# A change to a kernel

A Trainium2 kernel in raw Bass. Each change is traced through the code before it is run; then its result is given, and at the end why.

## The inputs

From the reference program:

~~~python
D_MODEL = 1024
BATCH = 1
SEQ = 1024
DEPTH = 2
DEC_BATCH = 8
DEC_SEQ = 1
PAST_LEN = 4096
PAGE_SIZE = 128
N_META = 16
N_A_LAYERS = DEPTH // 2
N_B_LAYERS = DEPTH - N_A_LAYERS
POOL_WINDOWS = (2, 4, 8, 16)
N_POOL_GROUPS = len(POOL_WINDOWS)
POOL_GROUP = D_MODEL // N_POOL_GROUPS
POOL_HIST = max(POOL_WINDOWS) - 1
N_HEADS = 8
QK_NOPE = 128
QK_ROPE = 64
V_HEAD = 128
Q_LORA = 384
KV_LORA = 256
ROPE_THETA = 10000.0
D_FF = -(-8 * D_MODEL // (3 * 256)) * 256
ALPHA = (2 * DEPTH) ** 0.25
BETA = (8 * DEPTH) ** -0.25
Q_BLOCK = 128
LN_EPS = 1e-5
RMS_EPS = 1e-6
SM_SCALE = (QK_NOPE + QK_ROPE) ** -0.5
kernel_name = "yoco_pool_mla_decoder_step"
_drawn_inputs = setup_inputs
def setup_inputs(seed: int = 0) -> dict:
    key = jax.random.key(seed)
    ks = jax.random.split(key, 24)
    n_pages = PAST_LEN // PAGE_SIZE
    n_used = DEC_BATCH * n_pages
    n_pool_pages = n_used + n_used // 4
    def nrm(k, shape, scale):
        return jax.random.normal(k, shape, jnp.float32) * scale
    page_table = jax.random.permutation(ks[5], n_pool_pages)[:n_used].reshape(DEC_BATCH, n_pages).astype(jnp.int32)
    return {
        'x_prompt': nrm(ks[0], (BATCH, SEQ, D_MODEL), 1.0),
        'x_sample': nrm(ks[1], (DEC_BATCH, DEC_SEQ, D_MODEL), 1.0),
        'state_pool': nrm(ks[2], (N_A_LAYERS, DEC_BATCH, POOL_HIST, D_MODEL), 1.0),
        'cache_ckv': nrm(ks[3], (n_pool_pages, PAGE_SIZE, KV_LORA), 1.0),
        'cache_kpe': nrm(ks[4], (n_pool_pages, PAGE_SIZE, QK_ROPE), 1.0),
        'page_table': page_table,
        'meta_tokens': nrm(ks[6], (N_META, D_MODEL), 1.0),
        'ln_g': 1.0 + nrm(ks[7], (DEPTH, 2, D_MODEL), 0.01),
        'ln_b': nrm(ks[8], (DEPTH, 2, D_MODEL), 0.01),
        'pool_w': nrm(ks[9], (N_A_LAYERS, N_POOL_GROUPS, POOL_GROUP, POOL_GROUP), POOL_GROUP ** -0.5 * BETA),
        'pool_scale': 1.0 + nrm(ks[10], (N_A_LAYERS, D_MODEL), 0.1),
        'w_gate': nrm(ks[11], (DEPTH, D_MODEL, D_FF), D_MODEL ** -0.5),
        'w_up': nrm(ks[12], (DEPTH, D_MODEL, D_FF), D_MODEL ** -0.5),
        'w_down': nrm(ks[13], (DEPTH, D_FF, D_MODEL), D_FF ** -0.5 * BETA),
        'wq_a': nrm(ks[14], (N_B_LAYERS, D_MODEL, Q_LORA), D_MODEL ** -0.5),
        'q_norm': 1.0 + nrm(ks[15], (N_B_LAYERS, Q_LORA), 0.01),
        'wq_b': nrm(ks[16], (N_B_LAYERS, Q_LORA, N_HEADS * (QK_NOPE + QK_ROPE)), Q_LORA ** -0.5),
        'wo': nrm(ks[17], (N_B_LAYERS, N_HEADS * V_HEAD, D_MODEL), (N_HEADS * V_HEAD) ** -0.5 * BETA),
        'wkv_a': nrm(ks[18], (D_MODEL, KV_LORA + QK_ROPE), D_MODEL ** -0.5),
        'kv_norm': 1.0 + nrm(ks[19], (KV_LORA,), 0.01),
        'wkv_b': nrm(ks[20], (KV_LORA, N_HEADS, QK_NOPE + V_HEAD), KV_LORA ** -0.5),
    }
def setup_inputs(seed=0):
    import zlib
    import numpy as np
    out = dict(_drawn_inputs(seed))
    spreads = {}
    factors = {'cache_ckv': 5.899,
     'cache_kpe': 8.0,
     'ln_g': 2.744,
     'ln_b': 2.685,
     'q_norm': 8.0,
     'kv_norm': 5.781}
    for name, (base, spread) in spreads.items():
        noise = np.random.default_rng([zlib.crc32(name.encode()), seed]).standard_normal(out[name].shape)
        drawn = base * np.exp(spread * noise) if base else spread * noise
        out[name] = __import__('jax').numpy.asarray(drawn.astype(out[name].dtype))
    for name, factor in factors.items():
        out[name] = (out[name] * factor).astype(out[name].dtype)
    return out
~~~

## The kernel

This version passes the check below. Parts that the changes do not touch are left out, as marked.

~~~python
from contextlib import ExitStack
import numpy as np
import concourse.bass as bass
from concourse import mybir
from concourse.alu_op_type import AluOpType as ALU
F32 = mybir.dt.float32
F32R = mybir.dt.float32r
I32 = mybir.dt.int32
ACT = mybir.ActivationFunctionType
AX = mybir.AxisListType
P = 128
BANK = 512
# ... lines 13 to 17 left out
DEPTH = 2
ALPHA = float((2 * DEPTH) ** 0.25)
# ... lines 20 to 25 left out
        self.at, n = {}, 0
# ... lines 27 to 61 left out
    nt = ns + nm
# ... lines 63 to 85 left out
    tiles = seq // P
# ... lines 87 to 98 left out
PARTS = 3
class Sems:
    STAGES = ("mix", "ffn0", "att", "ffn1")
    def __init__(self, ctx, nc, tiles, steps):
# ... lines 103 to 107 left out
        ffn = dict(every, unit_done=2 * rows * steps, unit_taken=2 * rows * steps, steps=2 * steps - 2, x_scaled=rows)
# ... lines 109 to 113 left out
    def shared(self, name):
        stage, _, rest = name.partition("_")
        if stage not in self.STAGES:
            return name, 0
        before = self.STAGES[:self.STAGES.index(stage)]
        return rest, sum(self.totals[b].get(rest, 0) for b in before)
    def __getitem__(self, name):
        name, _ = self.shared(name)
# ... lines 122 to 124 left out
    def at(self, name, n):
        return self[name], self.shared(name)[1] + n
class Chain:
    def __init__(self, eng, sem, base=0):
        self.eng, self.sem, self.base, self.n = eng, sem, base, 0
# ... lines 130 to 135 left out
def hi_part(act, hi, src, scale=1.0):
    return act.activation(hi, src, ACT.Copy, scale=scale)
def lo_part(dve, lo, src, hi, scale=None):
    if scale is None:
        return dve.tensor_tensor(lo, src, hi.bitcast(F32), ALU.subtract)
    return dve.scalar_tensor_tensor(out=lo, in0=src, scalar=scale, in1=hi.bitcast(F32),
                                    op0=ALU.mult, op1=ALU.subtract)
def product(pe, out, still, moving, start, stop):
    pe.matmul(out, still[0], moving[0], start=start, stop=False)
    pe.matmul(out, still[0], moving[1], start=False, stop=False)
    return pe.matmul(out, still[1], moving[0], start=False, stop=stop)
def product_tail(pe, out, still, moving, start, stop):
    pe.matmul(out, still, moving[0], start=start, stop=False)
    return pe.matmul(out, still, moving[1], start=False, stop=stop)
# ... lines 150 to 164 left out
def rows_of(k, t, nt):
    return k.x_main[:, t, :] if t < k.tiles else k.x_tail[0:nt, :]
def unit_bank(u):
    return UNIT_BANKS[u % 3]
def pe_unit_free(pe, k, ph, u):
    if not isinstance(u, int) or u >= 3:
        pe.wait_ge(*k.s.at(ph + "_unit_taken", u - 2))
def dve_add_unit(dve, k, ph, u, t, e, nt, scaled, chain):
    s = k.s
    dve.wait_ge(*s.at(ph + "_unit_done", u + 1))
    row = rows_of(k, t, nt)[:, e * BANK:(e + 1) * BANK]
    ps = k.ps[:, unit_bank(2 * t + e), :]
# ... lines 177 to 180 left out
    if t < k.tiles:
        add(ps).then_inc(s[ph + "_unit_taken"], 1)
        return
    chain.link(add(ps[0:nt]))
    dve.tensor_tensor(row, row, ps[LO:LO + nt], ALU.add).then_inc(s[ph + "_unit_taken"], 1)
def dve_row_stats(dve, k, ph, t, nt, chain, taken):
    s, n = k.s, (P if t < k.tiles else nt)
    row = rows_of(k, t, nt)
    dve.wait_ge(*s.at(ph + "_unit_taken", taken))
    st = k.stats[:, t % 2]
    for e in range(2):
        ins = dve.bn_stats(st[0:n, e, :], row[:, e * BANK:(e + 1) * BANK])
# ... lines 193 to 197 left out
def act_root(act, k, ph, t, nt):
    n = P if t < k.tiles else nt
    act.wait_ge(*k.s.at(ph + "_stats", t + 1))
    act.activation(k.root[0:n, t:t + 1], k.mean_var[0:n, t, 1:2], ACT.Sqrt, bias=k.ln_eps[0:n, 0:1],
                   scale=1.0).then_inc(k.s[ph + "_root"], 1)
def newton_rsqrt(dve, r, root, var_eps, tmp, chain):
    chain.link(dve.reciprocal(r, root))
    chain.link(dve.tensor_scalar(tmp, var_eps, r, r, ALU.mult, ALU.mult))
    chain.link(dve.tensor_scalar(tmp, tmp, -0.5, 1.5, ALU.mult, ALU.add))
    chain.link(dve.tensor_scalar(r, r, tmp, None, ALU.mult))
def dve_row_scale(dve, k, ph, t, nt, chain):
# ... lines 209 to 212 left out
    newton_rsqrt(dve, k.scale[0:n, col], k.root[0:n, col], k.var_eps[0:n, col], k.newton[0:n, col], chain)
    dve.tensor_scalar(k.shift[0:n, col], k.mean_var[0:n, t, 0:1], k.scale[0:n, col], -1.0,
                      ALU.mult, ALU.mult).then_inc(k.s[ph + "_scale"], 1)
def act_normalise(act, k, ph, t, nt):
    n = P if t < k.tiles else nt
    row = rows_of(k, t, nt)
    act.wait_ge(*k.s.at(ph + "_scale", t + 1))
    act.activation(row, row, ACT.Identity, bias=k.shift[0:n, t:t + 1],
                   scale=k.scale[0:n, t:t + 1]).then_inc(k.s[ph + "_normed"], 1)
def pool_gain_bias(pool, k, ph, t, nt):
    n = P if t < k.tiles else nt
    row = rows_of(k, t, nt)
    if t == 0:
        pool.wait_ge(*k.s.at(ph + "_gain_in", 32))
    pool.wait_ge(*k.s.at(ph + "_normed", t + 1))
    pool.tensor_tensor(row, row, k.gain[0:n, :], ALU.mult).then_inc(k.s[ph + "_gained"], 1)
    pool.wait_ge(*k.s.at(ph + "_gained", t + 1))
    pool.tensor_tensor(row, row, k.bias[0:n, :], ALU.add).then_inc(k.s[ph + "_rows"], 1)
def sp_load_gain(sp, k, ph, layer, which):
# ... lines 232 to 267 stand in the diff
            cols = slice(k.seq, k.seq + nt)
            yield 2 * t, src, k.xt_hi[:, :, cols], k.xt_lo[:, :, cols]
def act_turned_hi(act, k, ph, t, nt):
    for n, src, hi, _ in turned_parts(k, ph, t, nt):
        act.wait_ge(*k.s.at(ph + "_turned", n + 1))
        hi_part(act, hi, src).then_inc(k.s[ph + "_turned_hi"], 1)
def dve_turned_lo(dve, k, ph, t, nt):
    for n, src, hi, lo in turned_parts(k, ph, t, nt):
        dve.wait_ge(*k.s.at(ph + "_turned_hi", n + 1))
        lo_part(dve, lo, src, hi).then_inc(k.s[ph + "_turned_lo"], 1)
def pe_norm_stage(pe, k, ph, nt, units, turn, between=None):
    for step in range(k.tiles + 4):
# ... lines 280 to 285 left out
def act_norm_stage(act, k, ph, nt, turn, extra=None):
    for step in range(k.tiles + 4):
# ... lines 288 to 295 left out
def dve_norm_stage(dve, k, ph, nt, turn, scaled, unit0=0, extra=None):
    chain = Chain(dve, *k.s.at(ph + "_norm_steps", 0))
    for step in range(k.tiles + 5):
# ... lines 299 to 312 left out
def mixer_sp(sp, k):
    s = k.s
    nt = k.ns + k.nm
# ... lines 316 to 330 left out
    sp_load_gain(sp, k, "mix", 0, 0)
# ... lines 332 to 334 left out
    k.n_stored += 3
def mixer_fold_gain(eng, k):
    chain = Chain(eng, k.s["pool_fold_steps"])
    eng.wait_ge(k.s["pool_w_in"], 32)
    for h in range(2):
        ins = eng.tensor_tensor(k.pool_raw[:, h:k.kc:2, :], k.pool_raw[:, h:k.kc:2, :],
                                k.pool_gain[:, :].rearrange("p (g e) -> p g e", g=4), ALU.mult)
        chain.link(ins)
# ... lines 343 to 355 stand in the diff
    pe.wait_ge(s["kept_in"], 16)
    pe.wait_ge(s["bands_in"], 16)
    pe.wait_ge(s["tail_in"], 32)
    def pool_half(t, half):
        n = 2 * t + half
        if half == 0 and t < k.tiles:
            pe.wait_ge(s["x_in%d" % t], 16)
        if half == 0 and t == k.tiles:
            pe.wait_ge(s["hist_in"], 16 * (k.ns + 1))
        if n >= 2:
            pe.wait_ge(s["pooled_lo"], n - 1)
        for j in range(4):
            kc = 4 * half + j
            g, cols = kc // 2, slice(kc * P, (kc + 1) * P)
# ... lines 370 to 381 left out
    def unit(t, e):
# ... lines 383 to 385 left out
        pe.wait_ge(s["pooled_lo"], 2 * t + 1 + e)
        pe_unit_free(pe, k, "mix", u)
        for g in (2 * e, 2 * e + 1):
            cols = slice((g % 2) * 256, (g % 2 + 1) * 256)
            for h in range(2):
                kc = 2 * g + h
                w = (k.pool_hi[:, kc, :], k.pool_lo[:, kc, :])
                if t < k.tiles:
                    mm = product(pe, k.ps[:, unit_bank(u), cols],
                                 (k.pooled_hi[:, t % 2, kc, :], k.pooled_lo[:, t % 2, kc, :]), w, h == 0, h == 1)
                else:
                    mm = product_tail(pe, k.ps[0:LO + nt, unit_bank(u), cols], k.pooled_tail[:, kc, 0:LO + nt],
# ... lines 398 to 407 left out
def pooled_parts(k, t, half):
    nt = k.ns + k.nm
    if t < k.tiles:
        src = k.ps[:, POOLED_BANKS[half], :].rearrange("p (j n) -> p j n", j=4)
        return (src, k.pooled_hi[:, t % 2, 4 * half:4 * half + 4, :], k.pooled_lo[:, t % 2, 4 * half:4 * half + 4, :])
    src = k.ps[:, POOLED_BANKS[half], 0:4 * nt].rearrange("p (j n) -> p j n", j=4)
    return (src, k.pooled_tail[:, 4 * half:4 * half + 4, 0:nt], k.pooled_tail[:, 4 * half:4 * half + 4, LO:LO + nt])
def mixer_act(act, k):
    s = k.s
    def pooled(t):
        for half in range(2):
# ... lines 419 to 421 left out
            src, hi, _ = pooled_parts(k, t, half)
            hi_part(act, hi, src).then_inc(s["pooled_hi"], 1)
    pooled(0)
    for n in range(2):
        act.wait_ge(s["pool_fold_steps"], 2)
        hi_part(act, k.pool_hi[:, 4 * n:4 * n + 4, :], k.pool_raw[:, 4 * n:4 * n + 4, :]).then_inc(s["pool_w_hi"], 1)
    weights = first_weights(k, act, 0, True)
    def extra(step):
        if step < k.tiles:
            pooled(step + 1)
        weights(step)
    act_norm_stage(act, k, "mix", k.ns + k.nm, True, extra)
def mixer_dve(dve, k):
    s = k.s
    def pooled(t):
        for half in range(2):
            dve.wait_ge(s["pooled_hi"], 2 * t + half + 1)
            src, hi, lo = pooled_parts(k, t, half)
            lo_part(dve, lo, src, hi).then_inc(s["pooled_lo"], 1)
# ... lines 441 to 444 left out
    for n in range(2):
        dve.wait_ge(s["pool_w_hi"], n + 1)
        lo_part(dve, k.pool_lo[:, 4 * n:4 * n + 4, :], k.pool_raw[:, 4 * n:4 * n + 4, :],
                k.pool_hi[:, 4 * n:4 * n + 4, :]).then_inc(s["pool_w_lo"], 1)
    weights = first_weights(k, dve, 0, False)
    def extra(step):
        if step < k.tiles:
            pooled(step + 1)
        weights(step)
    dve_norm_stage(dve, k, "mix", k.ns + k.nm, True, True, extra=extra)
def mixer_pool(pool, k):
    pool.wait_ge(k.s["block_ready"], 4)
    pool.memset(k.q_all, 0.0).then_inc(k.s["pads"], 1)
# ... lines 458 to 463 stand in the diff
        self.steps = k.ff // (2 * P)
        self.x_ph = ("mix", "att")[layer]
    def name(self, name):
        return self.ph + "_" + name
    def s(self, name):
        return self.k.s[self.name(name)]
    def part(self, p):
        width = -(-(self.k.seq + self.nt) // (2 * PARTS)) * 2
        return p * width, min((p + 1) * width, self.k.seq + self.nt)
    def pieces(self, p):
        a, b = self.part(p)
        if b <= self.k.seq:
            return [(0, 0, b - a, a)]
        return [(0, 0, self.k.seq - a, a), (1, self.k.seq - a, b - a, 0)]
    def h_view(self, par, part, slot, piece):
        where, a, b, at = piece
# ... lines 480 to 488 stand in the diff
            body(2 * j + 1, 1)
            body(2 * j + 2, 0)
        for st in range(self.steps - 2, self.steps):
            body(st, st % 2)
        last()
    def raw(self, i):
        return self.k.raw[:, i % 3, :]
    def wgu(self, st, c_slot, m, part):
        if self.layer == 1 and isinstance(st, int) and st == 0 and c_slot == 0:
            return self.k.wgu_first[:, m, part]
        return self.k.wgu[:, c_slot, m, part]
# ... lines 500 to 503 left out
    def sp(self, sp):
        k = self.k
        def tile(st, i, src):
            if self.layer == 0 and isinstance(st, int) and st == 0:
# ... lines 508 to 511 left out
            if not (isinstance(st, int) and 6 * st + i < 3):
                sp.wait_ge(*self.k.s.at(self.name("w_lo"), 6 * st + i - 2))
            sp.dma_start(src[0], src[1]).then_inc(self.s("raw_in%d" % (i % 3)), 16)
        def gate_up(c, m, i):
            w = (k.w_gate, k.w_up)[m]
            return (self.raw(i).rearrange("p (c n) -> p c n", c=k.kc),
                    w[self.layer].rearrange("(c p) f -> p c f", p=P)[:, :, bass.ts(c, P)])
        def down(c, i):
            return self.raw(i), k.w_down[self.layer][bass.ts(c, P), :]
        def body(st, par):
            if isinstance(st, int) and st == 0:
                plan = [("g", 0), ("g", 1), ("g", 2)]
            elif isinstance(st, int) and st == self.steps - 1:
# ... lines 525 to 527 left out
            for n, (kind, c) in enumerate(plan):
                for m in range(2):
                    i = 2 * n + m
                    tile(st, i, gate_up(c, m, i) if kind == "g" else down(c + m, i))
        self.steps_of(sp, body, lambda: sp_load_gain(sp, k, self.ph, self.layer, 1))
    def latent_products(self, pe):
# ... lines 534 to 536 left out
        return between if self.layer == 0 else None
    def latent_weights(self, eng, step, act):
        if self.layer == 0 and step == 3:
            for n in range(4):
                latent_split(eng, self.k, n, act)
    def split_tile(self, eng, st, i, hi, lo, act):
        if act:
            eng.wait_ge(*self.k.s.at(self.name("raw_in%d" % (i % 3)), 16 * (2 * st + i // 3 + 1)))
            hi_part(eng, hi, self.raw(i)).then_inc(self.s("w_hi"), 1)
        else:
            eng.wait_ge(*self.k.s.at(self.name("w_hi"), 6 * st + i + 1))
# ... lines 548 to 554 stand in the diff
    def split_down(self, eng, st, i, group, act):
        if act and not (isinstance(group, int) and group < 1):
            eng.wait_ge(*self.k.s.at(self.name("unit_done"), 18 * group))
# ... lines 558 to 579 stand in the diff
        if not (isinstance(st, int) and st == 0 and g < 2):
            pe.wait_ge(*self.k.s.at(self.name("h_mul"), 2 * PARTS * st + g - 1))
# ... lines 582 to 593 stand in the diff
            if t == 0:
                pe.wait_ge(*self.k.s.at(self.name("h_lo"), 2 * (PARTS + 1) * (group + 1)))
                pe.wait_ge(*self.k.s.at(self.name("w_lo"), 6 * group + 10 if not (isinstance(group, int) and group == self.steps - 1)
                           else 6 * self.steps))
            for e in range(2):
                u = 18 * group + 2 * t + e
                pe_unit_free(pe, k, self.ph, u)
                out = ps[:, unit_bank(2 * t + e), :]
                cols = slice(e * BANK, (e + 1) * BANK)
                for c in range(2):
                    w = (k.wd[:, 0, c, cols], k.wd[:, 1, c, cols])
                    if t < k.tiles:
                        rows = slice(t * P, (t + 1) * P)
                        mm = product(pe, out, (k.h[:, par, 0, c, rows], k.h[:, par, 1, c, rows]), w, c == 0, c == 1)
                    else:
# ... lines 609 to 618 stand in the diff
                down(st - 1, 1 - par, t)
# ... lines 620 to 683 stand in the diff
            if isinstance(st, int) and st == 1 or not isinstance(st, int):
                dve.wait_ge(*self.k.s.at(self.name("x_scaled"), k.tiles + 1))
            for t in range(k.tiles + 1):
                for e in range(2):
                    dve_add_unit(dve, k, self.ph, 18 * (st - 1) + 2 * t + e, t, e, nt, False, chain)
        def last():
            self.split_down(dve, self.steps - 1, 4, self.steps - 1, False)
            dve_norm_stage(dve, k, self.ph, nt, self.layer == 0, False, unit0=18 * (self.steps - 1),
# ... lines 692 to 703 left out
    for slot in range(3):
# ... lines 705 to 710 left out
def latent_sp(sp, k):
    s = k.s
    sp.wait_ge(*s.at("ffn0_w_lo", 6 * k.ffn[0].steps))
# ... lines 714 to 726 left out
    for t in range(k.tiles + 1):
        sp.wait_ge(s["lat_ready"], t + 1)
        row = k.lat_row[:, t % 3, :]
        if t < k.tiles:
            at = slice(k.nm + t * P, k.nm + (t + 1) * P)
            sp.dma_start(k.ckv_prompt[0, at, :], row[:, 0:k.rank]).then_inc(s["lat_out%d" % (t % 3)], 16)
            sp.dma_start(k.kpe_prompt[0, at, :], row[:, k.rank:k.rank + k.rope]).then_inc(s["lat_out%d" % (t % 3)], 16)
        else:
            ns, nt = k.ns, k.ns + k.nm
            sp.dma_start(k.ckv_prompt[0, 0:k.nm, :], row[ns:nt, 0:k.rank]).then_inc(s["lat_out%d" % (t % 3)], 16)
            sp.dma_start(k.kpe_prompt[0, 0:k.nm, :], row[ns:nt, k.rank:k.rank + k.rope]).then_inc(s["lat_out%d" % (t % 3)], 16)
            sp.dma_start(k.ckv_sample[:, 0, :], row[0:ns, 0:k.rank]).then_inc(s["lat_out%d" % (t % 3)], 16)
            sp.dma_start(k.kpe_sample[:, 0, :], row[0:ns, k.rank:k.rank + k.rope]).then_inc(s["lat_out%d" % (t % 3)], 16)
def lat_outs(k, slot):
    return sum(4 if t == k.tiles else 2 for t in range(k.tiles + 1) if t % 3 == slot)
def latent_split(eng, k, n, act):
    s = k.s
    hi, lo = k.lat_w(n)
    if act:
        if n == 0:
            eng.wait_ge(*s.at("ffn0_gu_done", 2 * PARTS * k.ffn[0].steps))
# ... lines 748 to 750 left out
        hi_part(eng, hi, k.lat_raw(n)).then_inc(s["lat_w_hi"], 1)
    else:
        eng.wait_ge(s["lat_w_hi"], n + 1)
        lo_part(eng, lo, k.lat_raw(n), hi).then_inc(s["lat_w_lo"], 1)
def latent_unit(pe, k, u):
    s, nt, half = k.s, k.ns + k.nm, k.tiles + 1
    t, w = u % half, latent_width(k, u)
    if u == 0:
        pe.wait_ge(*s.at("ffn0_unit_taken", 18 * k.ffn[0].steps))
# ... lines 760 to 766 left out
    for kc in range(k.kc):
# ... lines 768 to 778 left out
    s, nt = k.s, k.ns + k.nm
# ... lines 780 to 790 left out
    for step in range(2, latent_tasks(k) + 3):
# ... lines 792 to 796 left out
    half, nt = k.tiles + 1, k.ns + k.nm
    t, b0 = u % half, LAT_BLOCKS * (u // half)
    n = P if t < k.tiles else nt
    ps = k.ps[:, u % 4, 0:LAT_BLOCKS * n].rearrange("p (b n) -> p b n", b=LAT_BLOCKS)
# ... lines 801 to 805 left out
def latent_act(act, k):
    s, nt, half = k.s, k.ns + k.nm, k.tiles + 1
    for step in range(latent_tasks(k) + 3):
# ... lines 809 to 812 left out
        if u < latent_tasks(k):
# ... lines 814 to 824 left out
            act.activation(k.lat_root[0:n, u:u + 1], k.lat_ss[0:n, u:u + 1], ACT.Sqrt, bias=k.rms_eps[0:n, 0:1],
                           scale=1.0 / rms).then_inc(s["lat_root"], 1)
            if u == 4:
                latent_split(act, k, 4, True)
        if step >= 3:
# ... lines 830 to 834 left out
            hi_part(act, hi, src).then_inc(s["lat_hi"], 1)
def latent_dve(dve, k):
    s, nt, half = k.s, k.ns + k.nm, k.tiles + 1
# ... lines 838 to 841 left out
        ps = k.ps[:, unit_bank(u), 0:w]
# ... lines 843 to 874 left out
    def lo(u):
        dve.wait_ge(s["lat_hi"], u + 1)
        src, hi, lo, sample = latent_parts(k, u)
        if sample is not None:
            dve.tensor_copy(sample[1], sample[0])
        lo_part(dve, lo, src, hi).then_inc(s["lat_lo"], 1)
    for step in range(latent_tasks(k) + 4):
# ... lines 882 to 892 left out
def latent_pool(pool, k):
    pool.wait_ge(*k.s.at("ffn0_unit_done", 18 * k.ffn[0].steps))
    end = k.nm + k.seq
    for part in range(2):
        pool.memset(k.lat[:, part, 0:LAT_BLOCKS, end:k.keys].bitcast(F32), 0.0).then_inc(k.s["lat_pads"], 1)
def values_slot(h):
    return h % 3
PROLOGUE = [("qp", 0, 0, 0), ("qp", 0, 1, 1), ("qn", 0, 0, 2), ("kn", 0, 0, 3), ("v", 0, 0, 4), ("qn", 0, 1, 6),
# ... lines 901 to 917 left out
def unit_numbers(k):
    order = [u[:3] for u in PROLOGUE]
# ... lines 920 to 938 left out
    for place, (b, slot) in enumerate(fill):
# ... lines 940 to 949 left out
def heads_sp(sp, k):
# ... lines 951 to 957 left out
    def load_rotary(j):
        for h in range(2):
            first = k.head_q * (2 * j + h) + P
# ... lines 961 to 988 left out
def split_own(eng, k, h, act):
    s = k.s
    for n, (raw, parts) in enumerate(((k.wn_raw(h), k.wn), (k.wk_raw(h), k.wk))):
        if act:
# ... lines 993 to 997 left out
            hi_part(eng, parts[:, 0], raw).then_inc(s["own_w_hi"], 1)
        else:
            eng.wait_ge(s["own_w_hi"], 2 * h + n + 1)
            lo_part(eng, parts[:, 1], raw, parts[:, 0]).then_inc(s["own_w_lo"], 1)
def split_rotary(eng, k, j, act):
    s = k.s
    if act:
# ... lines 1005 to 1007 left out
        hi_part(eng, k.wr[:, 0], k.wr_raw(j)).then_inc(s["wr_hi"], 1)
    else:
        eng.wait_ge(s["wr_hi"], j + 1)
        lo_part(eng, k.wr[:, 1], k.wr_raw(j), k.wr[:, 0]).then_inc(s["wr_lo"], 1)
def split_values(eng, k, j, act):
    s = k.s
    if act:
# ... lines 1015 to 1017 left out
        hi_part(eng, k.wv[:, 0], k.wv_raw).then_inc(s["wv_hi"], 1)
    else:
        eng.wait_ge(s["wv_hi"], j + 1)
        lo_part(eng, k.wv[:, 1], k.wv_raw, k.wv[:, 0]).then_inc(s["wv_lo"], 1)
# ... lines 1022 to 1045 left out
def heads_pe(pe, k):
# ... lines 1047 to 1139 left out
    def scores(h, i):
# ... lines 1141 to 1168 left out
        pieces, w = score_pieces(k, i)
# ... lines 1170 to 1190 left out
        for place, (b, slot) in enumerate(fills[f]):
# ... lines 1192 to 1211 left out
        for n, (b, slot) in enumerate(slots):
# ... lines 1213 to 1243 left out
def heads_act(act, k):
    s = k.s
    def unit(u):
# ... lines 1247 to 1256 left out
        if kind == "v":
            for src, hi, _ in values_parts(k, h, t, bank):
                hi_part(act, hi, src).then_inc(s["v_hi"], 1)
            return
        src, hi, _ = unit_out(k, kind, h, t, bank)
        hi_part(act, hi, src, k.sm_scale if kind == "qn" else 1.0).then_inc(s["hd_unit_hi"], 1)
    def rotary_query(h):
# ... lines 1264 to 1266 left out
        for t in range(2):
# ... lines 1268 to 1270 left out
            hi_part(act, k.qp[rows, half, cols], k.rotated[rows, t, :]).then_inc(s["qp_hi"], 1)
    def sample_queries(j):
# ... lines 1273 to 1277 left out
        act.activation(k.key_w.rearrange("p m n -> p (m n)"), k.ps[:, 2, :], ACT.Copy).then_inc(s["sq_copied"], 1)
    def exp(m):
        i = m % 8
        pieces, w = score_pieces(k, i)
# ... lines 1282 to 1288 left out
    def turned(m, f):
# ... lines 1290 to 1296 left out
        for place, slot, count in runs_of(fills[f]):
            src, hi, _ = turned_view(k, g, m, place, slot, count)
            hi_part(act, hi, src).then_inc(s["pt_hi"], 1)
    def out(g):
        h, gp = g // 4, g % 4
        act.wait_ge(s["pv_done"], g + 1)
        act.activation(k.ot[:, h, gp * 256:(gp + 1) * 256], k.ps[:, 7, 0:256], ACT.Copy).then_inc(s["o_copied"], 1)
# ... lines 1304 to 1341 left out
    src = k.ps[:, 5 + g % 2, place * P:(place + count) * P].rearrange("p (b n) -> p b n", b=count)
    return src, k.pt[:, 0, slot:slot + count, cols], k.pt[:, 1, slot:slot + count, cols]
def heads_dve(dve, k):
    s = k.s
    def unit(u):
        kind, h, t, bank = u
        number = k.unit_no[u[:3]]
        if kind == "qp":
# ... lines 1350 to 1355 left out
            dve.tensor_tensor(rotated, k.ps[:, bank, :], k.rope_cols[:, 0, cols], ALU.mult).then_inc(s["hd_unit_lo"], 1)
            dve.tensor_tensor(k.swapped[t], k.swapped[t], k.rope_cols[:, 1, cols], ALU.mult).then_inc(s["qp_steps"], 1)
# ... lines 1358 to 1361 left out
        if kind == "v":
# ... lines 1363 to 1365 left out
            for n, (src, hi, lo) in enumerate(parts):
                lo_part(dve, lo, src, hi).then_inc(s["v_lo"], 1)
# ... lines 1368 to 1370 left out
        src, hi, lo = unit_out(k, kind, h, t, bank)
        dve.wait_ge(s["hd_unit_hi"], operands_before(number))
        lo_part(dve, lo, src, hi, k.sm_scale if kind == "qn" else None).then_inc(s["hd_unit_lo"], 1)
    def operands_before(number):
        return sum(v <= number for u, v in k.unit_no.items() if u[0] in ("qn", "kn"))
    def rotary_query(h):
        half = h % 2
        rows, others = slice(64 * half, 64 * half + 64), slice(64 - 64 * half, 128 - 64 * half)
        for t in range(2):
            cols = slice(t * BANK, (t + 1) * BANK)
            dve.wait_ge(s["qp_hi"], 2 * h + t + 1)
            lo_part(dve, k.qp[others, half, cols], k.rotated[rows, t, :], k.qp[rows, half, cols]).then_inc(s["qp_lo"], 1)
    def sample_queries(j):
        dve.wait_ge(s["sq_copied"], 5 * j + 4)
        src = k.ps[:, 7, 256:272].rearrange("p (h b) -> p h b", h=2)
        dve.tensor_scalar(k.sq_nope, src, k.sm_scale, None, ALU.mult).then_inc(s["sq_taken"], 1)
        o = KEPT.at["rope_sample"][0]
        cos, sin = k.kept[:, o:o + 1], k.kept[:, o + 1:o + 2]
        dve.tensor_scalar(k.sq_swapped, k.sq_swapped, sin, k.sm_scale, ALU.mult, ALU.mult).then_inc(s["sq_steps"], 1)
        dve.tensor_scalar(k.sq_rotated, k.ps[:, 7, 272:280], cos, k.sm_scale, ALU.mult, ALU.mult).then_inc(s["sq_steps"], 1)
# ... lines 1391 to 1399 left out
    def row_max(m):
        i = m % 8
        pieces, w = score_pieces(k, i)
# ... lines 1403 to 1411 left out
    def normalise(m):
        pieces, w = score_pieces(k, m % 8)
# ... lines 1414 to 1417 left out
        dve.tensor_scalar(p, p, k.row_inv[:, m % 2:m % 2 + 1], None, ALU.mult).then_inc(s["p_ready"], 1)
    def turned(m, f):
# ... lines 1420 to 1424 left out
        for place, slot, count in runs_of(fills[f]):
            src, hi, lo = turned_view(k, g, m, place, slot, count)
            lo_part(dve, lo, src, hi).then_inc(s["pt_lo"], 1)
# ... lines 1428 to 1465 left out
def heads_pool(pool, k):
    pool.wait_ge(k.s["lat_unit_done"], latent_tasks(k))
    for part in range(2):
        pool.memset(k.pt[:, part, EXTRA_SLOT, 0:P].bitcast(F32), 0.0).then_inc(k.s["extra_zero"], 1)
        for slot in range(3):
            pool.memset(k.v[:, part, slot, 0, :].bitcast(F32), 0.0).then_inc(k.s["extra_zero"], 1)
# ... lines 1472 to 1501 left out
def split_outputs(k, eng, b, c, act):
# ... lines 1503 to 1507 left out
    if act:
        if h == 0:
            eng.wait_ge(k.s["dpv_done"], 7 * CHUNKS)
        hi_part(eng, k.xt_hi[:, h, 0:k.seq], k.ot[:, h, :]).then_inc(k.s["o_hi"], 1)
    else:
# ... lines 1513 to 1515 left out
        lo_part(eng, k.xt_lo[:, h, 0:k.seq], k.ot[:, h, :], k.xt_hi[:, h, 0:k.seq]).then_inc(k.s["o_lo"], 1)
# ... lines 1517 to 1520 left out
    for slot in range(3):
# ... lines 1522 to 1532 left out
def decode_pool(pool, k):
# ... lines 1534 to 1536 left out
    def load(u):
        if u >= 4:
            pool.wait_ge(s["dc_lo"], u - 3)
        row = k.block_now[:, u % 4:u % 4 + 1]
        pool.tensor_copy(row, k.block[:, u:u + 1]).then_inc(s["block_copied"], 1)
        pool.wait_ge(s["block_copied"], u + 1)
        for src, dst in ((ckv, k.cache_raw(u % 4)[:, 0:1024]), (kpe, k.cache_raw(u % 4)[:, 1024:1280])):
# ... lines 1544 to 1568 left out
def decode_pe(pe, k):
# ... lines 1570 to 1583 left out
    def scores(b, c):
# ... lines 1585 to 1591 left out
        for m in range(3):
            pe.wait_ge(s["kt_lo"], 3 * u + m + 1)
            _, hi, lo = key_part(k, c, m)
# ... lines 1595 to 1597 left out
            else:
                for par in range(2):
                    part = out.rearrange("p (m a n) -> p m a n", m=2, a=2)[:, :, par, :]
# ... lines 1601 to 1606 left out
        slot = vb % 2
# ... lines 1608 to 1688 left out
def decode_act(act, k):
    s = k.s
    def step(b, par, c, keys, sc, va):
        def key_hi(m):
# ... lines 1693 to 1696 left out
            src, hi, _ = key_part(k, c, m)
            hi_part(act, hi, src).then_inc(s["kt_hi"], 1)
# ... lines 1699 to 1709 left out
        if c == 0 and keys:
            if b:
                act.wait_ge(s["kt_used"], 3 * CHUNKS * b)
            hi_part(act, k.band_q[:, :, BAND_HI:BAND_HI + 8], k.q_of(b)).then_inc(s["band_hi"], 1)
        if c == 0 and softmax_of(b):
            act.wait_ge(s["kt_used"], 3 * CHUNKS * b)
            act.activation(k.scores_s, k.ps[0:64, SCORE_BANK, :], ACT.Copy).then_inc(s["ds_steps"], 1)
# ... lines 1717 to 1737 left out
def decode_dve(dve, k):
    s = k.s
    def step(b, par, c, keys, sc, va):
        def key_lo(m):
            dve.wait_ge(s["kt_hi"], 3 * (CHUNKS * b + c) + m + 1)
            src, hi, lo = key_part(k, c, m)
            lo_part(dve, lo, src, hi).then_inc(s["kt_lo"], 1)
        if c == LAG and output_of(b):
# ... lines 1746 to 1758 left out
            dve.tensor_scalar(rows, rows, k.sum_inv, None, ALU.mult).then_inc(s["out_norm"], 1)
# ... lines 1760 to 1786 left out
        if c == 1 and softmax_of(b):
            dve.wait_ge(s["small"], 1 + 3 * (b - 1) + 2)
            dve.tensor_scalar(k.neg_m, k.ps[0:64, SMALL_BANK, 64:65], -1.0, None, ALU.mult).then_inc(s["neg_taken"], 1)
# ... lines 1790 to 1801 left out
        if keys:
            dve.wait_ge(s["dc_hi"], CHUNKS * b + c + 1)
            lo_part(dve, k.values[:, par, c, :, 256:512], k.cache_raw(c % 4)[:, 0:1024].rearrange("p (i e) -> p i e", i=4),
                    k.values[:, par, c, :, 0:256]).then_inc(s["dc_lo"], 1)
        split_outputs(k, dve, b, c, False)
    decode_steps(step)
def samples_operand(dve, k):
    s = k.s
    dve.wait_ge(s["tail_out"], 1)
    src = k.ps[:, TAIL_BANK, 0:64].rearrange("p (h b) -> p h b", h=k.heads)
    dve.tensor_copy(k.xt_tail[:, :, 0:k.ns], src).then_inc(s["o_tail"], 1)
    dve.wait_ge(s["o_tail"], 1)
    lo_part(dve, k.xt_tail[:, :, LO:LO + k.ns], src, k.xt_tail[:, :, 0:k.ns]).then_inc(s["o_tail"], 1)
# ... lines 1815 to 1827 left out
def project_split(eng, k, act):
    s = k.s
    for c in range(k.heads):
        if act:
            eng.wait_ge(s["wo_in%d" % (c % 3)], 16 * (c // 3 + 1))
            hi_part(eng, k.wo[:, 0, c, :], k.raw[:, c % 3, :]).then_inc(s["wo_hi"], 1)
        else:
            eng.wait_ge(s["wo_hi"], c + 1)
            lo_part(eng, k.wo[:, 1, c, :], k.raw[:, c % 3, :], k.wo[:, 0, c, :]).then_inc(s["wo_lo"], 1)
def project_pe(pe, k):
    s, ns = k.s, k.ns
    def units(t):
        for e in range(2):
# ... lines 1841 to 1856 left out
            mm.then_inc(s["att_unit_done"], 1)
# ... lines 1858 to 1862 left out
def project_dve(dve, k):
    weights = first_weights(k, dve, 1, False)
# ... lines 1865 to 1871 left out
def trunk(nc, k):
    k.ns, k.nm = k.x_sample.shape[0], k.meta_tokens.shape[0]
    k.seq, k.d = k.x_prompt.shape[1:]
    k.tiles, k.kc = k.seq // P, k.d // P
# ... lines 1876 to 1881 left out
    nt = k.ns + k.nm
    k.n_stored = 0
    with ExitStack() as ctx:
# ... lines 1885 to 1890 left out
        k.ps = ctx.enter_context(nc.psum_tensor("ps", [P, 8, BANK], F32))
# ... lines 1892 to 1905 left out
        k.pooled_hi, k.pooled_lo = cut(split, XT + 8192, 2, k.kc, P), cut(split, XT + 10240, 2, k.kc, P)
# ... lines 1907 to 1912 left out
        k.silu, k.hidden = cut(plain, TMP, 2, BANK), cut(plain, TMP + 1024, 2, BANK)
# ... lines 1914 to 1926 left out
        k.root, k.var_eps, k.scale, k.shift, k.newton = (cut(plain, M2 + 42 + 9 * i, k.tiles + 1) for i in range(5))
# ... lines 1928 to 1950 left out
        at = [0]
# ... lines 1952 to 1980 left out
        at[0] = 0
        k.values, k.key_t, k.band_q, k.prob_t = take(2, CHUNKS, 4, 512), take(2, 1280), take(4, BAND), take(4, P)
        assert at[0] <= R_SIZE
        at = [GB]
# ... lines 1985 to 2009 left out
        ffn = k.ffn = [Ffn(k, 0, nt), Ffn(k, 1, k.ns)]
        block = ctx.enter_context(nc.Block())
        @block.sync
        def _(sp):
# ... lines 2014 to 2024 left out
        def _(pe):
# ... lines 2026 to 2033 left out
        def _(act):
# ... lines 2035 to 2044 left out
        def _(dve):
# ... lines 2046 to 2054 left out
        def _(pool):
# ... lines 2056 to 2066 left out
def shapes_and_constants(a):
# ... lines 2068 to 2076 left out
    scale = (nope + rope) ** -0.5
# ... lines 2078 to 2101 left out
~~~

## The check

Each version is built for the chip and then run in the instruction-level simulator with its race detector on. The run must end, and the outputs must be finite and agree with the reference within bounds. A version can fail by a data race, a semaphore race, a deadlock, NaN or inf, wrong values, a read of memory that it has not written, or a refusal by the build. The simulator fills memory that was never written with NaN and refuses most reads of bytes that still belong to an earlier tile.

## Change 1, to the kernel above

~~~diff
--- before.py
+++ after.py
@@ -232,36 +232,54 @@
     sp.dma_start(k.gain[:, :], k.ln_g[layer, which, :].partition_broadcast(P)).then_inc(k.s[ph + "_gain_in"], 16)
     sp.dma_start(k.bias[:, :], k.ln_b[layer, which, :].partition_broadcast(P)).then_inc(k.s[ph + "_gain_in"], 16)
 TURN_BANKS = 3
-def turn_bank(k, t, b):
-    if t >= k.tiles - 1:
-        return 7 if t == k.tiles else 2 + b
-    return (2 * t + b) % TURN_BANKS
+def turn_bank(k, ph, t, b):
+    if ph == "ffn0":
+        if t >= k.tiles - 1:
+            return 7 if t == k.tiles else 2 + b
+        return (2 * t + b) % TURN_BANKS
+    if t >= k.tiles - 2:
+        return 5 if t == k.tiles else (7, 4)[b]
+    return b
+def pe_turn_free(pe, k, ph, t, b):
+    n = 2 * t + b
+    if ph == "ffn0":
+        if n >= TURN_BANKS:
+            pe.wait_ge(*k.s.at(ph + "_turned_lo", n + 1 - TURN_BANKS))
+        return
+    if t == k.tiles:
+        pe.wait_ge(*k.s.at(ph + "_unit_taken", 2 * k.tiles + 1))
+        return
+    if n == 2 * (k.tiles - 2) and ph == "mix":
+        pe.wait_ge(k.s["pooled_lo"], 2 * k.tiles + 1)
+    if n == 2 * (k.tiles - 2) + 1:
+        pe.wait_ge(*k.s.at(ph + "_unit_taken", 2 * k.tiles))
+    if n >= 2:
+        pe.wait_ge(*k.s.at(ph + "_turned_lo", n - 1))
 def pe_turn(pe, k, ph, t, nt):
     s = k.s
     pe.wait_ge(*s.at(ph + "_rows", t + 1))
     row = rows_of(k, t, nt)
     if t < k.tiles:
         for b in range(2):
-            if 2 * t + b >= TURN_BANKS:
-                pe.wait_ge(*s.at(ph + "_turned_lo", 2 * t + b + 1 - TURN_BANKS))
+            pe_turn_free(pe, k, ph, t, b)
             for j in range(4):
-                mm = pe.transpose(k.ps[:, turn_bank(k, t, b), j * P:(j + 1) * P],
+                mm = pe.transpose(k.ps[:, turn_bank(k, ph, t, b), j * P:(j + 1) * P],
                                   row[:, (4 * b + j) * P:(4 * b + j + 1) * P], k.ident)
             mm.then_inc(s[ph + "_turned"], 1)
     else:
-        pe.wait_ge(*s.at(ph + "_turned_lo", 2 * t + 1 - TURN_BANKS))
+        pe_turn_free(pe, k, ph, t, 0)
         for j in range(k.kc):
-            mm = pe.transpose(k.ps[:, turn_bank(k, t, 0), j * nt:(j + 1) * nt], row[:, j * P:(j + 1) * P],
+            mm = pe.transpose(k.ps[:, turn_bank(k, ph, t, 0), j * nt:(j + 1) * nt], row[:, j * P:(j + 1) * P],
                               k.ident[0:nt, 0:nt])
         mm.then_inc(s[ph + "_turned"], 1)
 def turned_parts(k, ph, t, nt):
     if t < k.tiles:
         for b in range(2):
             cols = slice(t * P, (t + 1) * P)
-            src = k.ps[:, turn_bank(k, t, b), :].rearrange("p (j n) -> p j n", j=4)
+            src = k.ps[:, turn_bank(k, ph, t, b), :].rearrange("p (j n) -> p j n", j=4)
             yield 2 * t + b, src, k.xt_hi[:, 4 * b:4 * b + 4, cols], k.xt_lo[:, 4 * b:4 * b + 4, cols]
     else:
-        src = k.ps[:, turn_bank(k, t, 0), 0:k.kc * nt].rearrange("p (j n) -> p j n", j=k.kc)
+        src = k.ps[:, turn_bank(k, ph, t, 0), 0:k.kc * nt].rearrange("p (j n) -> p j n", j=k.kc)
         if ph == "ffn0":
             yield 2 * t, src, k.xt_tail[:, :, 0:nt], k.xt_tail[:, :, LO:LO + nt]
         else:
@@ -343,13 +361,22 @@
 POOLED_BANKS = (7, 3)
 def first_gate_up(k, pe, layer):
     def between(step):
-        if step >= k.tiles + 2:
-            k.ffn[layer].first_product(pe, step - k.tiles - 2)
+        if step in FIRST_PRODUCTS:
+            k.ffn[layer].gate_up(pe, 0, FIRST_PRODUCTS.index(step))
     return between
+FIRST_PRODUCTS = (8, 9, 11)
+def first_hidden(k, eng, layer, step, act):
+    if step in (10, 11):
+        (k.ffn[layer].act_hidden if act else k.ffn[layer].dve_hidden)(eng, 0, 0, step - 10)
 def first_weights(k, eng, layer, act):
     def extra(step):
         if step == k.tiles - 2:
             k.ffn[layer].split_first(eng, act)
+        if step == k.tiles:
+            if layer == 1 and act:
+                eng.wait_ge(*k.s.at("att_unit_done", 2 * (k.tiles + 1)))
+            k.ffn[layer].split_gate_up(eng, 0, 2, 1, 1, act)
+        first_hidden(k, eng, layer, step, act)
     return extra
 def mixer_pe(pe, k):
     s, nt = k.s, k.ns + k.nm
@@ -458,6 +485,8 @@
     pool.memset(k.pooled_tail.bitcast(F32), 0.0).then_inc(k.s["pads"], 1)
     pool.memset(k.xt_tail.bitcast(F32), 0.0).then_inc(k.s["pads"], 1)
     pool_norm_stage(pool, k, "mix", k.ns + k.nm)
+def gu_bank(g, m):
+    return (2, 0)[g % 2] + m
 class Ffn:
     def __init__(self, k, layer, nt):
         self.k, self.layer, self.nt, self.ph = k, layer, nt, "ffn%d" % layer
@@ -480,9 +509,14 @@
         if where == 0:
             return self.k.h[:, par, part, slot, at:at + b - a]
         return self.k.h_tail[:, par, slot, part * LO:part * LO + b - a]
-    def h_count(self, q):
-        chunk, r = q // PARTS, q % PARTS
-        return (PARTS + 1) * chunk + r + 1 + (r == PARTS - 1)
+    def order(self, st):
+        if isinstance(st, int) and st == 0:
+            return [(0, 0), (1, 0), (0, 1), (1, 1), (0, 2), (1, 2)]
+        return [(slot, p) for slot in range(2) for p in range(PARTS)]
+    def h_count(self, st, q):
+        if q < 0:
+            return q
+        return sum(len(self.pieces(p)) for _, p in self.order(st)[:q + 1])
     def steps_of(self, eng, body, last):
         body(0, 0)
         with eng.Fori(0, (self.steps - 3) // 2) as j:
@@ -548,7 +582,7 @@
             lo_part(eng, lo, self.raw(i), hi).then_inc(self.s("w_lo"), 1)
     def split_gate_up(self, eng, st, i, c, slot, act):
         if act and not (isinstance(c, int) and c < 2):
-            eng.wait_ge(*self.k.s.at(self.name("gu_done"), PARTS * c - PARTS))
+            eng.wait_ge(*self.k.s.at(self.name("gu_done"), 5 if isinstance(c, int) and c == 2 else PARTS * c - PARTS))
         for m in range(2):
             hi, lo = (self.k.wgu[:, slot, m, q].rearrange("p c n -> p (c n)") for q in range(2))
             self.split_tile(eng, st, i + m, hi, lo, act)
@@ -558,22 +592,20 @@
         for m in range(2):
             self.split_tile(eng, st, i + m, self.k.wd[:, 0, m, :], self.k.wd[:, 1, m, :], act)
     def weights(self, eng, st, chunk_slot, act):
-        first = isinstance(st, int) and st == 0
         last = isinstance(st, int) and st == self.steps - 1
         if chunk_slot == 0:
-            if first:
-                self.split_gate_up(eng, 0, 2, 1, 1, act)
-            else:
-                self.split_gate_up(eng, st, 0, 2 * st + 1, 1, act)
-                self.split_down(eng, st, 2, st - 1, act)
+            self.split_gate_up(eng, st, 0, 2 * st + 1, 1, act)
+            self.split_down(eng, st, 2, st - 1, act)
         elif not last:
             self.split_gate_up(eng, st, 4, 2 * st + 2, 0, act)
-    def gate_up(self, pe, st, slot, p):
+    def gate_up(self, pe, st, g):
         k, ps = self.k, self.k.ps
-        c = 2 * st + slot
-        g = PARTS * slot + p
-        if isinstance(st, int) and st == 0 and slot == 0:
-            pe.wait_ge(*k.s.at(self.x_ph + "_turned_lo", (2 * k.tiles - 2, 2 * k.tiles, 2 * k.tiles + 1)[p]))
+        slot, p = self.order(st)[g]
+        if isinstance(st, int) and st == 0:
+            if g == 0 and self.layer == 0:
+                pe.wait_ge(k.s["pooled_lo"], 2 * k.tiles + 2)
+            if g in (0, 1, 4):
+                pe.wait_ge(*k.s.at(self.x_ph + "_turned_lo", {0: 6, 1: 12, 4: 17}[g]))
         if p == 0:
             ready = (2 + 2 * slot) if isinstance(st, int) and st == 0 else 6 * st + 2 * slot
             pe.wait_ge(*self.k.s.at(self.name("w_lo"), ready))
@@ -582,12 +614,10 @@
         a, b = self.part(p)
         for m in range(2):
             for kc in range(k.kc):
-                mm = product(pe, ps[:, 2 * (g % 2) + m, 0:b - a],
+                mm = product(pe, ps[:, gu_bank(g, m), 0:b - a],
                              (self.wgu(st, slot, m, 0)[:, kc, :], self.wgu(st, slot, m, 1)[:, kc, :]),
                              (k.xt_hi[:, kc, a:b], k.xt_lo[:, kc, a:b]), kc == 0, kc == k.kc - 1)
         mm.then_inc(self.s("gu_done"), 1)
-    def first_product(self, pe, p):
-        self.gate_up(pe, 0, 0, p)
     def pe(self, pe):
         k, nt, ps = self.k, self.nt, self.k.ps
         def down(group, par, t):
@@ -609,10 +639,8 @@
                         mm = product_tail(pe, out[0:LO + nt], k.h_tail[:, par, c, 0:LO + nt], w, c == 0, c == 1)
                 mm.then_inc(self.s("unit_done"), 1)
         def body(st, par):
-            for slot in range(2):
-                for p in range(PARTS):
-                    if not (isinstance(st, int) and st == 0 and slot == 0 and p < PARTS - 1):
-                        self.gate_up(pe, st, slot, p)
+            for g in range(len(FIRST_PRODUCTS) if isinstance(st, int) and st == 0 else 0, 2 * PARTS):
+                self.gate_up(pe, st, g)
             if isinstance(st, int) and st == 0:
                 return
             for t in range(k.tiles + 1):
@@ -620,64 +648,67 @@
         last = self.steps - 1
         self.steps_of(pe, body, lambda: pe_norm_stage(pe, k, self.ph, nt, lambda t: down(last, last % 2, t),
                                                       self.layer == 0, self.latent_products(pe)))
+    def act_hidden(self, act, st, par, g):
+        k = self.k
+        slot, p = self.order(st)[g]
+        n = 2 * PARTS * st + g
+        a, b = self.part(p)
+        act.wait_ge(*self.k.s.at(self.name("gu_done"), n + 1))
+        if not (isinstance(n, int) and n < 2):
+            act.wait_ge(*self.k.s.at(self.name("h_mul"), n - 1))
+        act.activation(k.silu[:, g % 2, 0:b - a], k.ps[:, gu_bank(g, 0), 0:b - a], ACT.Silu).then_inc(self.s("silu"), 1)
+        act.wait_ge(*self.k.s.at(self.name("h_mul"), n + 1))
+        if not (isinstance(st, int) and st < 2) and g == 0:
+            act.wait_ge(*self.k.s.at(self.name("unit_done"), 18 * (st - 1)))
+        for piece in self.pieces(p):
+            hi_part(act, self.h_view(par, 0, slot, piece), k.hidden[:, g % 2, piece[1]:piece[2]])\
+                .then_inc(self.s("h_hi"), 1)
     def act(self, act):
         k, nt = self.k, self.nt
-        def silu(st, slot, p):
-            g = PARTS * slot + p
-            n = 2 * PARTS * st + g
-            a, b = self.part(p)
-            act.wait_ge(*self.k.s.at(self.name("gu_done"), n + 1))
-            if not (isinstance(n, int) and n < 2):
-                act.wait_ge(*self.k.s.at(self.name("h_mul"), n - 1))
-            act.activation(k.silu[:, g % 2, 0:b - a], k.ps[:, 2 * (g % 2), 0:b - a], ACT.Silu).then_inc(self.s("silu"), 1)
-        def hidden_hi(st, slot, p, par):
-            g = PARTS * slot + p
-            act.wait_ge(*self.k.s.at(self.name("h_mul"), 2 * PARTS * st + g + 1))
-            if not (isinstance(st, int) and st < 2) and slot == 0 and p == 0:
-                act.wait_ge(*self.k.s.at(self.name("unit_done"), 18 * (st - 1)))
-            for piece in self.pieces(p):
-                hi_part(act, self.h_view(par, 0, slot, piece), k.hidden[:, g % 2, piece[1]:piece[2]])\
-                    .then_inc(self.s("h_hi"), 1)
+        def scale_row(t):
+            row = rows_of(k, t, nt)
+            if t == 0:
+                act.wait_ge(*k.s.at(self.x_ph + "_turned", 17))
+            act.activation(row, row, ACT.Copy, scale=ALPHA).then_inc(self.s("x_scaled"), 1)
         def body(st, par):
-            if self.layer == 1 and isinstance(st, int) and st == 0:
-                act.wait_ge(*k.s.at("att_unit_done", 2 * (k.tiles + 1)))
-            for slot in range(2):
-                self.weights(act, st, slot, True)
-                for p in range(PARTS):
-                    silu(st, slot, p)
-                    hidden_hi(st, slot, p, par)
-            if isinstance(st, int) and st == 0:
-                for t in range(k.tiles + 1):
-                    row = rows_of(k, t, nt)
-                    act.wait_ge(*k.s.at(self.x_ph + "_turned", 17))
-                    act.activation(row, row, ACT.Copy, scale=ALPHA).then_inc(self.s("x_scaled"), 1)
+            first = isinstance(st, int) and st == 0
+            for g in range(2 if first else 0, 2 * PARTS):
+                if g == 0:
+                    self.weights(act, st, 0, True)
+                if g == (5 if first else PARTS):
+                    self.weights(act, st, 1, True)
+                self.act_hidden(act, st, par, g)
+                if first:
+                    for t in ((), (), (), (0, 1, 2), (3, 4, 5), (6, 7, 8))[g]:
+                        scale_row(t)
         def last():
             self.split_down(act, self.steps - 1, 4, self.steps - 1, True)
             act_norm_stage(act, k, self.ph, nt, self.layer == 0, lambda step: self.latent_weights(act, step, True))
         self.steps_of(act, body, last)
+    def dve_hidden(self, dve, st, par, g):
+        k = self.k
+        slot, p = self.order(st)[g]
+        n = 2 * PARTS * st + g
+        a, b = self.part(p)
+        dve.wait_ge(*self.k.s.at(self.name("silu"), n + 1))
+        if not (isinstance(n, int) and n < 2):
+            dve.wait_ge(*self.k.s.at(self.name("h_lo"), 2 * (PARTS + 1) * st + self.h_count(st, g - 2)))
+        dve.tensor_tensor(k.hidden[:, g % 2, 0:b - a], k.silu[:, g % 2, 0:b - a], k.ps[:, gu_bank(g, 1), 0:b - a],
+                          ALU.mult).then_inc(self.s("h_mul"), 1)
+        dve.wait_ge(*self.k.s.at(self.name("h_hi"), 2 * (PARTS + 1) * st + self.h_count(st, g)))
+        for piece in self.pieces(p):
+            lo_part(dve, self.h_view(par, 1, slot, piece), k.hidden[:, g % 2, piece[1]:piece[2]],
+                    self.h_view(par, 0, slot, piece)).then_inc(self.s("h_lo"), 1)
     def dve(self, dve):
         k, nt = self.k, self.nt
-        def mul(st, slot, p):
-            g = PARTS * slot + p
-            n = 2 * PARTS * st + g
-            a, b = self.part(p)
-            dve.wait_ge(*self.k.s.at(self.name("silu"), n + 1))
-            if not (isinstance(n, int) and n < 2):
-                dve.wait_ge(*self.k.s.at(self.name("h_lo"), 2 * (PARTS + 1) * st + self.h_count(g - 2)))
-            dve.tensor_tensor(k.hidden[:, g % 2, 0:b - a], k.silu[:, g % 2, 0:b - a], k.ps[:, 2 * (g % 2) + 1, 0:b - a],
-                              ALU.mult).then_inc(self.s("h_mul"), 1)
-        def hidden_lo(st, slot, p, par):
-            g = PARTS * slot + p
-            dve.wait_ge(*self.k.s.at(self.name("h_hi"), 2 * (PARTS + 1) * st + self.h_count(g)))
-            for piece in self.pieces(p):
-                lo_part(dve, self.h_view(par, 1, slot, piece), k.hidden[:, g % 2, piece[1]:piece[2]],
-                        self.h_view(par, 0, slot, piece)).then_inc(self.s("h_lo"), 1)
         def body(st, par):
-            for slot in range(2):
-                self.weights(dve, st, slot, False)
-                for p in range(PARTS):
-                    mul(st, slot, p)
-                    hidden_lo(st, slot, p, par)
+            first = isinstance(st, int) and st == 0
+            for g in range(2 if first else 0, 2 * PARTS):
+                if g == 0:
+                    self.weights(dve, st, 0, False)
+                if g == (5 if first else PARTS):
+                    self.weights(dve, st, 1, False)
+                self.dve_hidden(dve, st, par, g)
             if isinstance(st, int) and st == 0:
                 return
             chain = Chain(dve, *k.s.at(self.name("steps"), 2 * st - 2))
~~~

### Trace

1. Hunks in order.
 - `turn_bank` takes `ph`. In mix/att, tiles 0-5 use banks 0,1, tiles 6,7 use banks 7,4, the tail uses bank 5. ffn0 keeps its old map.
 - `pe_turn_free` holds the waits on `_turned_lo`, `_unit_taken`, `pooled_lo`.
 - `first_gate_up` issues products 0,1,2 at steps 8,9,11. `first_hidden` runs hidden pieces 0,1 at steps 10,11. The split of raw tiles 2,3 moves to step 8.
 - `gu_bank`: even g uses banks 2,3, odd g uses banks 0,1.
 - `order` and `h_count(st, q)` are new, with step 0 interleaved.
 - `split_gate_up` waits for `gu_done` 5 at c=2.
 - `gate_up`, `act_hidden`, `dve_hidden` are indexed by g. `scale_row` is spread over g=3,4,5. The layer 1 wait on `att_unit_done` moves.

2. Sizes. tiles=8. nt=24 in layer 0 and 8 in layer 1. D_FF=2816, so steps=11. Part width is 350 (0-350, 350-700, 700-1048), or 344 in layer 1. Part 2 has two pieces. Every product fits a 512-column bank.

3. Turn banks in mix/att. n=2..11 wait for `turned_lo` n-1, which covers n-2, the last user of bank b. n=12 goes to bank 7; in mix its last user is pooled half 0 of tile 8, count 17, and the wait is `2 * k.tiles + 1` = 17. n=13 goes to bank 4 and waits `unit_taken` 16. n=14 waits for 13 and n=15 for 14, so banks 7 and 4 are free again. The tail waits `unit_taken` 17. `UNIT_BANKS` is left out. With banks 4,5,6 by u%3, bank 4 ends with u=15 (taken 16) and bank 5 with u=16 (taken 17), which matches both waits exactly. Tail `unit_taken` comes after the second of its two reads.

4. Do products collide with turns? The Trainium skill's PSUM page makes two engines on one bank and quadrant an error, so each bank needs an order. g=0 writes banks 2,3: in mix bank 3 was the second pooled bank, and `pooled_lo` 18 covers it; bank 2 is no longer a turn bank. In att, `turned_lo` 6 follows earlier ACT and DVE work on their queues. g=1 writes banks 0,1, whose last turns are n=10,11; the wait is 12. g=2 waits `h_mul` 1 for banks 2,3, g=3 waits 2. At step st>0, g=0 waits 6*st-1, the multiplication of previous g=4, same banks. Ordered throughout.

5. Operands of step 0. g=0 needs columns 0-350: `turned_lo` 6 gives 384. g=2 needs up to 700: 12, already waited at g=1, gives 768. g=4 needs all: 17. Weights: at p=0, g=0 waits `w_lo` 2 and g=1 waits 4. The bytes are written first.

6. Weight slot 0 reuse. Chunk 0 is used by g=0,2,4, so `gu_done` 5 is the exact release for c=2. c=3 waits 6, and both chunks of step 0 are then done. c=4 waits 9, the first three products of step 1. ACT splits tiles 4,5 before hidden g=5. PE's g=5 waits `h_mul` 4 and does not need tiles 4,5. There is no cycle here.

7. `h_count`. Step 0 cumulative pieces are 1,2,3,4,6,8; later steps 1,2,4,5,6,8. The total is 8 in both, equal to `2 * (PARTS + 1)`. For q=-2 the value is -2: the previous step stood at 6 after g=4, correct also behind step 0. For q=-1 the old formula gave 4*(-1)+2+1+1 = 0, the new one gives -1. So at g=1 of step st DVE waits `h_lo` 8*st-1 while previous g=5 has two pieces, the second being increment 8*st. Can the new `tensor_tensor` overwrite `hidden[:, 1]` while that second `lo_part` still reads it?

8. Between them on DVE stands all of g=0 of step st. Its multiplication increments `h_mul` to 6*st+1. ACT waits for that count before its `hi_part` makes `h_hi` 8*st+1, and DVE waits for `h_hi` 8*st+1 before g=0's `lo_part`, thus before g=1's write. The multiplication follows the second piece on the DVE queue; the skill calls this queue strict FIFO. Its VectorE page warns that the gap in which the pipe empties does not make a written value visible; here the earlier access is a read. ACT's read of the old `hidden` is covered too, since previous `lo_part` waited on `h_hi`. The weaker count closes through this round trip.

9. Early hidden pieces. ACT at step 10 waits `gu_done` 1, from PE step 8, then `h_mul` 1 from DVE at its step 10; DVE waits `silu` 1, then `h_hi` 1. PE's g=2 at step 11 needs only `h_mul` 1. At step 11, g=1 needs `gu_done` 2 from PE step 9. Could a turn stand in the way? PE's turn of tile 7 waits `turned_lo` 13 and 14, DVE's tile 6. If DVE does the lo part of a step before `extra`, this progresses. The bodies of the norm stages are left out, so this order is not decided by the printed lines.

10. Step 8, layer 1. ACT waits `att_unit_done` 18 before splitting tiles 2,3, replacing the removed wait in `act.body`. DVE's lo waits `w_hi`, its multiplication waits `silu`, so both inherit that wait. PE's unit 17 needs `unit_taken` 15, earlier DVE work. Layer 0 has no such wait: whether `wgu` slot 1 shares bytes with pool weights still read by tail units is in left-out layout lines. By step 10 the silu, hidden and h buffers come after the norm chain.

11. Remaining hunks. `scale_row(0)` waits `_turned` 17, so all transposes have read the rows; `x_scaled` still reaches 9, the DVE wait of step 1. Hidden pieces g=0,1 are done once in the norm stage and loops start at 2, so none is doubled; PE starts at 3. Down units reuse banks 4,5 after turns; PE passed `turned_lo` 17 at g=4. In these hunks ACT and DVE touch PSUM with fp32 reads only, and PE writes with first products started.

12. Forecast: every changed count that can be traced lands on its required increment. The riskiest new access is g=1's write of `hidden` behind the count 8*st-1, closed by `dve.wait_ge(... "h_hi" ...)` of g=0. What stays open is the unseen place of `extra` and the unseen layout under `wgu` slot 1. A pass is expected.

Verdict before the run: it passes the check (chance of passing: 77 in 100).

### Result

The version passed the check. It also gave the right result on a Trainium2 chip.

## Why change 1 passed

A near version deadlocked:

~~~text
DeadlockException: Deadlock detected!
simulate(): machine quiescent with 17 timeline(s) still parked — deadlock:
  Core 0: DVE waits for ACT, ACT waits for PE, PE waits for DVE.
  The program has branches, so an instruction said to be still to come may never run.
  Core 0: DVE is stuck at I-19605 (FusedRegOps, just before kernel.py:180): x_scaled (Sem217) is 6 and must be >= 9. ACT I-14059 (Activation, kernel.py:672) would add 1, but comes 1348 instructions after I-11876, where ACT is stuck; 5 more instructions would add to it.
[cut]
~~~

From that version to this one:

~~~diff
--- before.py
+++ after.py
@@ -680,8 +680,6 @@
                 self.act_hidden(act, st, par, g)
                 if first:
-                    for t in ((), (), (), (0, 1), (2, 3), (4, 5))[g]:
+                    for t in ((), (), (), (0, 1, 2), (3, 4, 5), (6, 7, 8))[g]:
                         scale_row(t)
-                if isinstance(st, int) and st == 1 and g in (1, 2, 3):
-                    scale_row(5 + g)
         def last():
             self.split_down(act, self.steps - 1, 4, self.steps - 1, True)
~~~

Spreading the row scaling over the hidden pieces is where the count could most easily have been lost. DVE, at the end of its first loop step, waits `self.name("x_scaled"), k.tiles + 1`, which is 9. The condition `or not isinstance(st, int)` makes it do so in every loop trip. The passing version issues all nine increments in the body with plain integer step 0: `((), (), (), (0, 1, 2), (3, 4, 5), (6, 7, 8))[g]` gives 3+3+3.

The near version issued 2+2+2 = 6 there and left rows 6, 7 and 8 to `isinstance(st, int) and st == 1 and g in (1, 2, 3)`. Step 1 exists only as `body(2 * j + 1, 1)` inside `eng.Fori`, where `st` is built from the loop variable and is no Python integer. The branch is therefore never emitted. The integer steps are 0 and the last two of eleven.

The message agrees: `x_scaled` "is 6 and must be >= 9". ACT's next increment is 1348 instructions beyond the one where it is stuck. That one plus "5 more instructions" makes six, likely the other layer's step 0. DVE waits for ACT, ACT for PE and PE for DVE. The deciding rule comes from the code: increments guarded by an integer test must lie in an unrolled body. The message confirms the missing count.

The trace in hindsight. The forecast was right. Step 11 decided it: "`x_scaled` still reaches 9", which recounts as 3+3+3, all in step 0. It did not say why staying in the unrolled step matters.

Step 12 is false where it says "every changed count that can be traced lands on its required increment". At g=1 of a loop step the `h_lo` wait is 8*st-1, while the second piece of the previous g=5 is increment 8*st. Step 8 closes that through the `h_hi` wait of g=0.

Step 9 rested on left-out norm-stage bodies and step 10 on left-out layout. In step 10, "come after the norm chain" was a guess. The pass shows no deadlock from the place of `extra`. It gives no sign of a clash under `wgu` slot 1, and the chip's result was right.

To carry over. When increments are moved between the bodies of a partly unrolled loop, count those emitted before the wait, treating any branch guarded by `isinstance(st, int)` as absent where `st` comes from the loop variable.
